# A change to a kernel

A Trainium2 kernel in raw Bass. Each change is traced through the code before it is run; then its result is given, and at the end why.

## The inputs

From the reference program:

~~~python
D_MODEL = 1024
BATCH = 1
SEQ = 256
DEPTH = 2
D_FF = 2816
NORM_EPS = 1e-6
N_BRANCH = 3
RW_HEADS = 8
RW_HEAD_DIM = 64
RW_WIDTH = RW_HEADS * RW_HEAD_DIM
RW_DECAY_RANK = 64
RW_ICL_RANK = 64
RW_VRES_RANK = 32
RW_GATE_RANK = 128
RW_GN_EPS = 64e-5
CV_CHANNELS = 512
CONV_TAPS = 31
CV_LN_EPS = 1e-5
MLA_HEADS = 8
MLA_Q_RANK = 384
MLA_KV_RANK = 256
MLA_NOPE = 64
MLA_ROPE = 32
MLA_QK = MLA_NOPE + MLA_ROPE
MLA_V = 64
ROPE_THETA = 10000.0
Q_BLOCK = 128
RW_COLS = 3 * RW_WIDTH + 2 * RW_DECAY_RANK + 2 * RW_ICL_RANK + RW_GATE_RANK
CV_COLS = 2 * CV_CHANNELS
MLA_COLS = MLA_Q_RANK + MLA_KV_RANK + MLA_ROPE
GATE_COLS = N_BRANCH * D_MODEL
N_IN = RW_COLS + CV_COLS + MLA_COLS + GATE_COLS
kernel_name = 'hybrid_rwkv7_conformer_mla_encoder'
~~~

The reference program's inputs, by name, type and shape:

~~~text
x: float32 [1, 256, 1024]
positions: int32 [1, 256]
norm_ffn1: float32 [2, 1024]
ffn1_w1: float32 [2, 1024, 2816]
ffn1_w3: float32 [2, 1024, 2816]
ffn1_w2: float32 [2, 2816, 1024]
norm_mix: float32 [2, 1024]
w_in: float32 [2, 1024, 6688]
rw_mu: float32 [2, 1920]
rw_w0: float32 [2, 2, 512]
rw_w_up: float32 [2, 2, 64, 512]
rw_a0: float32 [2, 2, 512]
rw_a_up: float32 [2, 2, 64, 512]
rw_g_up: float32 [2, 128, 512]
rw_k_k: float32 [2, 512]
rw_k_a: float32 [2, 512]
rw_r_k: float32 [2, 8, 64]
rw_v0: float32 [1, 512]
rw_v_down: float32 [1, 1024, 32]
rw_v_up: float32 [1, 32, 512]
rw_gn_g: float32 [2, 512]
rw_gn_b: float32 [2, 512]
rw_w_branch: float32 [2, 512, 1024]
cv_dw_w: float32 [2, 31, 512]
cv_dw_b: float32 [2, 512]
cv_ln_g: float32 [2, 512]
cv_ln_b: float32 [2, 512]
cv_w_branch: float32 [2, 512, 1024]
mla_q_norm: float32 [2, 384]
mla_w_uq: float32 [2, 384, 768]
mla_kv_norm: float32 [2, 256]
mla_w_ukv: float32 [2, 256, 1024]
mla_qk_q_g: float32 [2, 96]
mla_qk_k_g: float32 [2, 96]
mla_w_branch: float32 [2, 512, 1024]
w_o: float32 [2, 1024, 1024]
norm_ffn2: float32 [2, 1024]
ffn2_w1: float32 [2, 1024, 2816]
ffn2_w3: float32 [2, 1024, 2816]
ffn2_w2: float32 [2, 2816, 1024]
~~~

## The kernel

This version passes the check below. Parts that the changes do not touch are left out, as marked.

~~~python
import numpy as np
from contextlib import ExitStack
import concourse.bass as bass
import concourse.mybir as mybir
F = mybir.dt.float32
R = mybir.dt.float32r
BF = mybir.dt.bfloat16
ALU = mybir.AluOpType
ACT = mybir.ActivationFunctionType
AX = mybir.AxisListType
P = 128
D = 1024
S = 256
DEPTH = 2
FF = 2816
KC = D // P
NFF = FF // P
NT = S // P
C = 64
NCH = S // C
H = 8
HD = 64
RW = H * HD
RC = RW // P
CV = 512
TAPS = 31
HALF = TAPS // 2
QR, KVR, ROPE, NOPE = 384, 256, 32, 64
QK = NOPE + ROPE
QC, KVC = QR // P, KVR // P
NORM_EPS, GN_EPS, LN_EPS = 1e-6, 64e-5, 1e-5
DECAY = float(np.exp(-0.5))
SCALE = float(QK) ** -0.5
LEVELS = 6
N_RW, N_VD, N_MLA, N_CV = 15, 1, 6, 8
T_FFN1 = 0
T_MLA = T_FFN1 + 3 * NFF
T_CV = T_MLA + N_MLA
T_RW = T_CV + N_CV
T_VD = T_RW + N_RW
T_BR = T_VD + N_VD
# ... lines 42 to 47 left out
TILES = -(-T_END // RAW) * RAW
DOWN_ENDS = [((c + 1) * NFF - 1) // KC for c in range(KC)]
# ... lines 50 to 58 stand in the diff
NV = 0
for _name, _n in (("norm_ffn1", KC), ("norm_mix", KC), ("norm_ffn2", KC), ("mu", N_RW), ("w0", 2 * RC),
                  ("a0", 2 * RC), ("k_k", RC), ("k_a", RC), ("r_k", RC), ("v0", RC), ("gn_g", RC),
                  ("gn_b", RC), ("cv_b", RC), ("ln_g", RC), ("ln_b", RC), ("q_norm", QC),
                  ("kv_norm", KVC), ("qk_q_n", 1), ("qk_q_r", 1), ("qk_k_n", 1), ("qk_k_r", 1), ("cv_w", RC * TAPS), ("keep", 1),
# ... lines 64 to 78 left out
    for _ in range(n):
# ... lines 80 to 84 left out
def constants():
# ... lines 86 to 127 left out
    sc = np.ones((P, 2, S))
# ... lines 129 to 135 left out
    put("eps", np.tile(np.array([NORM_EPS, GN_EPS, LN_EPS, 0.0]), (P, 1)))
    return c, masks
PIECES = KC
PAIRS = RC
# ... lines 140 to 149 stand in the diff
class Filling:
    def __init__(self, plan, work, unit):
        self.plan, self.work, self.unit, self.points = plan, work, unit, list(plan)
        self.pieces, self.done = 0, 0
    def at(self, point, lag=0):
        assert self.points.pop(0) == point, point
        self.pieces += self.plan[point]
        while self.done < self.pieces // self.unit - lag:
            next(self.work)
            self.done += 1
# ... lines 160 to 164 left out
class Steps:
# ... lines 166 to 168 left out
    def mark(self, key):
        self.n += 1
        assert key not in self.now, key
        self.now[key] = self.n
        return self.sem, 1
    def at(self, key):
        if self.known is None:
            return self.sem, 1
        total, values = self.known[self.name]
        return self.sem, self.layer * total + values[key]
    def counted(self):
        return self.n, self.now
def program(nc, x, pos, stream, vecs, cst_in, msk_in, lora, wuq_in, wukv_in, out, known):
    ctx = ExitStack()
    with ctx:
        def sb(name, shape, dt=F):
            return ctx.enter_context(nc.sbuf_tensor(name, shape, dt))
        def sem(name):
# ... lines 187 to 193 stand in the diff
        h_hi, h_lo = h[:, :, 0, :], h[:, :, 1, :]
        hx_hi, hx_lo = hx[:, :, 0, :], hx[:, :, 1, :]
        u_hi, u_lo = hx[:, 0:RC, 0, :], hx[:, 0:RC, 1, :]
        c_hi, c_lo = hx[:, RC:KC, 0, :], hx[:, RC:KC, 1, :]
# ... lines 198 to 207 left out
        with nc.sbuf_tensor("gg", [P, NFF, 2, S], R) as gg:
            pass
        arena = sb("arena", [P, ARENA])
        banks = ctx.enter_context(nc.psum_tensor("banks", [P, 8, 512], F))
        bank = [banks[:, i, :] for i in range(8)]
        def view(at, *shape):
            n = int(np.prod(shape))
            assert at + n <= ARENA, (at, shape)
            v = arena[:, at:at + n]
            if len(shape) == 2:
                v = v.rearrange("p (a b) -> p a b", b=shape[1])
            elif len(shape) == 3:
                v = v.rearrange("p (a b c) -> p a b c", b=shape[1], c=shape[2])
            elif len(shape) == 4:
                v = v.rearrange("p (a b c d) -> p a b c d", b=shape[1], c=shape[2], d=shape[3])
            return v
        Q1 = RC * S
# ... lines 225 to 229 left out
        M0 = 6 * Q1 + 16
# ... lines 231 to 235 left out
        ang = view(F1, 4, S)
        g_s, g_f = view(F1 + 6 * S, 2, S), view(F1 + 8 * S, 2, S)
# ... lines 238 to 248 stand in the diff
        qr, kro = view(MB + 2 * Q1, 2, S), view(MB + 2 * Q1 + 2 * S, 2, S)
        kr0, krt = view(MB + 3 * Q1, S), view(MB + 3 * Q1 + S, S)
        qrt = view(MB + 3 * Q1 + 2 * S, 2, S)
        kn_sq, qn_sq = view(MB + 4 * Q1, PAIRS, S), view(ARENA - 2 * Q1, PAIRS, S)
        qr_sq, kr_sq = view(ARENA - Q1, 2, S), view(ARENA - Q1 + 2 * S, S)
        vm = view(MB + 6 * Q1, NT, RW)
        prob = [view(o, 2, NT, S) for o in (MB + 4 * Q1, ARENA - 2 * Q1)]
        probT = [view(o, 2, NT, S) for o in (MB + 5 * Q1, ARENA - Q1)]
        rn8 = view(MB + 7 * Q1, 2, S)
        wuq = view(MB + 7 * Q1 + 2 * S, QC, H * QK)
        W2 = MB + 7 * Q1 + 2 * S + QC * H * QK
# ... lines 260 to 269 stand in the diff
        vt = view(ARENA - RC * S, NT, RW)
        kr = view(M0 + 4 * Q1, RC, NT, 2, P)
        bt = view(M0 + 6 * Q1, RC, S)
        kt = view(M0 + 7 * Q1, RC, S)
        tk = view(M0 + 8 * Q1, 3, NT, RW)
# ... lines 275 to 289 left out
        def cc(name, n, at=0, rows=P):
            o = CST[name] + at
            return cst[0:rows, o:o + n]
        def vv(name, i=0, a=0, b=P):
            o = VEC[name] + i
            return vec_t[a:b, o:o + 1]
# ... lines 296 to 317 left out
        vec = Steps(sem("vector_step"), "vec", known)
        act = Steps(sem("scalar_step"), "act", known)
        ten = Steps(sem("tensor_step"), "ten", known)
        poo = Steps(sem("pool_step"), "poo", known)
        out_done = sem("out_done")
        settles = sem("settles")
        def settled(eng):
            eng.sem_inc(settles, 1)
# ... lines 326 to 333 left out
        def _(sp):
# ... lines 335 to 347 left out
                sp.wait_ge(vec.sem, 1 if known is None else (DEPTH - 1) * known["vec"][0] +
                           known["vec"][1][("residual", 1, m)])
# ... lines 350 to 352 left out
        def _(pool):
# ... lines 354 to 356 left out
            def first_norm(base):
                for c in range(1, KC - 1):
# ... lines 359 to 362 left out
                    nc.gpsimd.tensor_tensor(fsq[:, 0, :], fsq[:, 0, :], fsq[:, c, :], ALU.add).then_inc(first_sums, 1)
            def norm(i):
                for c in range(1, KC - 1):
                    pool.wait_ge(*act.at(("squares", i, c)))
                    if c > 1:
                        pool.wait_ge(*poo.at(("sums", i, c - 1)))
                    settled(pool)
                    nc.gpsimd.tensor_tensor(fsq[:, 0, :], fsq[:, 0, :], fsq[:, c, :], ALU.add)\
                        .then_inc(*poo.mark(("sums", i, c)))
# ... lines 372 to 377 left out
            pool.dma_start(lo_w[:, :, :], lora[L]).then_inc(lora_in, 16)
# ... lines 379 to 382 left out
            settled(pool)
            for c in range(KC):
                nc.gpsimd.tensor_tensor(fsq[:, c, :], xT[:, c, :], rstd[:, 1, :], ALU.mult)\
                    .then_inc(*poo.mark(("x normed", c)))
            pool.wait_ge(*vec.at(("h lo", KC - 1)))
# ... lines 388 to 416 stand in the diff
            first_norm(L + 1)
            loop.__exit__(None, None, None)
# ... lines 419 to 424 left out
        def _(pe):
# ... lines 426 to 463 left out
            def ffn(f, tile0):
                t0 = L * TILES + tile0
# ... lines 466 to 524 left out
            def branch_pieces(order, b, bank0, nb, hi, lo):
                t0 = T_BR + order * (RC + KC)
# ... lines 527 to 552 left out
            def fill_r():
                pe.wait_ge(*act.at(("column", T_VD - 1)))
# ... lines 555 to 561 stand in the diff
            fa.at("latent squares")
            pe.wait_ge(*act.at("latent squares"))
            for a, b, o in ((0, QC, 0), (QC, QC + KVC, S)):
                for c in range(a, b):
                    m = TE.matmul(bank[0][:, o:o + S], cc("ones", P), sq_lat[:, c, :], start=c == a, stop=c == b - 1)
            m.then_inc(*ten.mark("latent norms"))
            fa.at("latents normed")
            pe.wait_ge(*vec.at("latents normed"))
# ... lines 570 to 588 left out
            pe.wait_ge(*vec.at("k rotary weighted"))
# ... lines 590 to 685 left out
            pe.wait_ge(*act.at("key squares"))
            for j in range(RC):
                m = TE.matmul(bank[4][0:H, 0:S], cc("es", H, j * SUMS), tA[:, j, :], start=j == 0, stop=j == RC - 1)
            m.then_inc(*ten.mark("key sums"))
# ... lines 690 to 696 left out
            pe.wait_ge(*vec.at("key inverse"))
            for j in range(RC):
                for e in range(2):
                    m = TE.matmul(bank[2 + j // 2][HD * e:HD * e + HD, (j % 2) * S:(j % 2 + 1) * S],
# ... lines 701 to 720 stand in the diff
            m.then_inc(*ten.mark("vt"))
            for d in range(2):
# ... lines 723 to 729 left out
                for b0, col in ((0, 0), (2, 1)):
                    for c in range(RC):
                        m = TE.matmul(bank[b0 + c // 2][:, (c % 2) * S:(c % 2 + 1) * S],
                                      lo_w[HD * d:HD * d + HD, col, c * P:(c + 1) * P],
# ... lines 734 to 740 stand in the diff
                if d == 0:
                    pe.wait_ge(*vec.at("kk"))
                pe.wait_ge(*act.at(("icl", d)))
                pe.wait_ge(*act.at(("sw", d)))
# ... lines 745 to 750 stand in the diff
                        m.then_inc(*ten.mark(("tk", d, q)))
                fr.at(("tk", d))
                pe.wait_ge(*act.at(("tk", d, 5)))
                for q in QUADS:
# ... lines 755 to 767 left out
                    m.then_inc(*ten.mark(("pairs", d, q)))
# ... lines 769 to 773 left out
                    m.then_inc(*ten.mark(("turned pairs", d, q)))
# ... lines 775 to 921 left out
        def _(sc):
            SE = nc.scalar
            def hi(L, m):
# ... lines 925 to 985 left out
            def h_round(c):
                sc.wait_ge(*poo.at(("x normed", c)))
                SE.mul(h_hi[:, c, :], fsq[:, c, :], vv("norm_mix", c)).then_inc(*act.mark(("h hi", c)))
# ... lines 989 to 997 left out
            def fill_a():
                for n in range(T_CV, T_BR):
                    src = bank[6 + (n - T_RW) % 2]
                    used(n)
                    if n < T_RW:
                        if (n - T_CV) % 2:
                            c = (n - T_CV) // 2
                            if c >= 2:
                                sc.wait_ge(*vec.at(("glu", c - 2)))
                            SE.activation(gs[:, c % 2, :], bank[6 + c % 2][:, S:2 * S], ACT.Sigmoid)\
                                .then_inc(*act.mark(("column", n)))
                    elif n < T_VD:
                        i = n - T_RW
                        sc.wait_ge(*(vec.at(("mixed", i - 4) if i >= 4 else "pp edges")))
                        SE.copy(pp[:, i % 4, 1:S + 1], src[:, 0:S]).then_inc(*act.mark(("column", n)))
                    else:
# ... lines 1014 to 1021 stand in the diff
                for c in range(0, KC, 2):
                    n = t0 + 3 * (c // 2)
                    hi(L, n + HL)
                    if order == 2:
                        hi(L, n + 1 + HL)
                    yield
                    for e in range(2):
# ... lines 1029 to 1031 left out
                        else:
                            sc.wait_ge(*vec.at(("glu", RC + back)))
                        used(n + 2 if order == 2 else n + 1 + e)
                        SE.activation(gs[:, e, :], bank[bank0 + (c + e) % nb][:, S:2 * S], ACT.Sigmoid)\
                            .then_inc(*act.mark(("gate", b, c + e)))
                        if order < 2 or e == 1:
                            hi(L, n + 1 + e + HL)
                        yield
# ... lines 1040 to 1061 stand in the diff
            SE.activation(sq_lat, lat, ACT.Square).then_inc(*act.mark("latent squares"))
            sc.wait_ge(*vec.at(("latent", N_MLA - 1)))
            SE.activation(kr_sq, rope_in, ACT.Square)
            fa.at("latent squares")
            sc.wait_ge(*ten.at("latent norms"))
            SE.activation(nrm[:, 0, :], bank[0][:, 0:S], ACT.Sqrt, bias=cc("eps", 1, 0), scale=1.0 / QR)
            SE.activation(nrm[:, 1, :], bank[0][:, S:2 * S], ACT.Sqrt, bias=cc("eps", 1, 0), scale=1.0 / KVR)\
                .then_inc(*act.mark("latent rms"))
            fa.at("latents normed")
            pairs = lambda b: bank[b].rearrange("p (j t) -> p j t", j=2)
            for g in range(2):
                sc.wait_ge(*ten.at(("k", g)))
                SE.copy(kn[:, 2 * g:2 * g + 2, :], pairs(2 + g)).then_inc(*act.mark(("k", g)))
            sc.wait_ge(*act.at(("k", 1)))
            SE.activation(kn_sq, kn, ACT.Square).then_inc(*act.mark("k squares"))
            sc.wait_ge(*ten.at("q rotary"))
            SE.copy(qr, pairs(0)).then_inc(*act.mark("q rotary"))
            sc.wait_ge(*act.at("q rotary"))
            SE.activation(qr_sq, qr, ACT.Square)
            for g in range(2):
                sc.wait_ge(*ten.at(("q", g)))
                SE.copy(qn[:, 2 * g:2 * g + 2, :], pairs(4 + g)).then_inc(*act.mark(("q", g)))
            sc.wait_ge(*act.at(("q", 1)))
            SE.activation(qn_sq, qn, ACT.Square).then_inc(*act.mark("q squares"))
            for t in range(NT):
                sc.wait_ge(*ten.at(("v", t)))
                SE.copy(vm[:, t, :], bank[1 + t][:, :]).then_inc(*act.mark(("v", t)))
# ... lines 1089 to 1091 left out
            SE.activation(rn8[0:2 * SUMS, 0, :], bank[0][0:2 * SUMS, 0:S], ACT.Sqrt, bias=cc("eps", 1, 0, 2 * SUMS),
                          scale=1.0 / QK).then_inc(*act.mark("rms"))
# ... lines 1094 to 1096 left out
            def exps(p):
# ... lines 1098 to 1101 left out
                for i in range(2 * NT):
                    e, t = i // NT, i % NT
                    SE.activation(prob[p % 2][:, e, t, :], bank[e][:, t * S:(t + 1) * S], ACT.Exp,
                                  bias=mx[:, p % 2, i:i + 1], scale=SCALE, accum_out=mx[:, p % 2, 4 + i:5 + i])\
                        .then_inc(*act.mark(("exp", p, i)))
            def u_round(j):
                sc.wait_ge(*ten.at(("attended", j)))
                SE.copy(u_hi[:, j, :], bank[4 + j % 2][:, 0:S]).then_inc(*act.mark(("u hi", 2, j)))
            exps(0)
            fa.at("scored", 1)
            for p in range(PAIRS):
# ... lines 1113 to 1117 left out
                for e in range(2):
                    sc.wait_ge(*ten.at(("probT", p, e)))
                    SE.copy(probT[p % 2][:, e, :, :], bank[2 + e][:, :].rearrange("p (b t) -> p b t", b=2))\
                        .then_inc(*act.mark(("probT", p, e)))
# ... lines 1122 to 1130 stand in the diff
            sc.wait_ge(*vec.at(("mixed", N_RW - 1)))
            SE.activation(wag[:, 0, :], wag[:, 0, :], ACT.Tanh).then_inc(*act.mark("wag tanh"))
            SE.activation(wag[:, 2, :], wag[:, 2, :], ACT.Sigmoid).then_inc(*act.mark("wag"))
            fr.at("key sums")
            sc.wait_ge(*ten.at("key sums"))
            SE.activation(rn_rw[0:H, 0, :], bank[4][0:H, 0:S], ACT.Sqrt).then_inc(*act.mark("key rms"))
            SE.preload_act_table(ACT.Sigmoid)
            fr.at("key inverse")
            sc.wait_ge(*ten.at("nu"))
            for c in range(RC):
                m = SE.activation(tB[:, c, :], bank[c // 2][:, (c % 2) * S:(c % 2 + 1) * S], ACT.Sigmoid,
# ... lines 1142 to 1168 stand in the diff
                    sc.wait_ge(*ten.at(("pq", 0, 1)))
                else:
                    sc.wait_ge(*vec.at("values"))
                    sc.wait_ge(*vec.at("kk"))
                sc.wait_ge(*ten.at(("lora", d, 0)))
                for c in range(RC):
                    m = SE.activation(tA[:, c, :], bank[c // 2][:, (c % 2) * S:(c % 2 + 1) * S], ACT.Sigmoid,
                                      bias=vv("w0", d * RC + c))
                m.then_inc(*act.mark(("sw", d)))
                sc.wait_ge(*ten.at(("lora", d, 1)))
                for c in range(RC):
                    m = SE.activation(tB[:, c, :], bank[2 + c // 2][:, (c % 2) * S:(c % 2 + 1) * S], ACT.Sigmoid,
                                      bias=vv("a0", d * RC + c))
                m.then_inc(*act.mark(("icl", d)))
                SE.preload_act_table(ACT.Exp)
                sc.wait_ge(*vec.at(("before", d)))
                SE.activation(tA, tC_, ACT.Exp, scale=-DECAY).then_inc(*act.mark(("w", d)))
                SE.activation(tD, tD, ACT.Exp, scale=-DECAY).then_inc(*act.mark(("wx", d)))
                sc.wait_ge(*act.at(("w", d)))
# ... lines 1188 to 1200 stand in the diff
                    SE.copy(slots(gv, q), bank[3 * q]).then_inc(*act.mark(("gv", d, q)))
                for q in QUADS:
                    sc.wait_ge(*ten.at(("x", d, q)))
                    SE.copy(slots(xs, q), bank[3 * q + 1]).then_inc(*act.mark(("x", d, q)))
                    sc.wait_ge(*ten.at(("y", d, q)))
                    SE.mul(slots(ys, q), bank[3 * q + 2], -1.0).then_inc(*act.mark(("y", d, q)))
# ... lines 1207 to 1210 left out
            sc.wait_ge(*vec.at("gn centred"))
            SE.activation(tB, osum, ACT.Square).then_inc(*act.mark("gn squares"))
            sc.wait_ge(*ten.at("gn sums"))
            SE.activation(rn_rw[0:H, 1, :], bank[4][0:H, 0:S], ACT.Sqrt, bias=cc("eps", 1, 1, H), scale=1.0 / HD)\
                .then_inc(*act.mark("gn rms"))
            used(T_BR + RC + KC - 1)
            for c in range(RC):
                sc.wait_ge(*vec.at(("rw out", c)))
                SE.copy(u_hi[:, c, :], osum[:, c, :]).then_inc(*act.mark(("u hi", 0, c)))
# ... lines 1220 to 1222 left out
            for c in range(KC):
                sc.wait_ge(*vec.at(("merge", 0, KC - 1)))
                used(T_WO - 1)
                SE.copy(h_hi[:, c, :], merged[:, c, :]).then_inc(*act.mark(("m hi", c)))
# ... lines 1227 to 1234 left out
        def _(ve):
            V = nc.vector
            TT, TS, STT = V.tensor_tensor, V.tensor_scalar, V.scalar_tensor_tensor
# ... lines 1238 to 1309 left out
            def ffn(f, tile0):
# ... lines 1311 to 1314 left out
                def glu(j):
# ... lines 1316 to 1394 left out
            def fill_a():
                for n in range(T_CV, T_BR):
# ... lines 1397 to 1399 left out
                    if n < T_RW and (n - T_CV) % 2:
# ... lines 1401 to 1403 left out
                        TT(upad[:, c, HALF:HALF + S], gs[:, c % 2, :], bank[6 + c % 2][:, 0:S], ALU.mult)\
                            .then_inc(*vec.mark(("glu", c)))
# ... lines 1406 to 1408 left out
            def branch_tiles(order, b, bank0, nb):
                t0 = T_BR + order * (RC + KC)
                for c in range(0, KC, 2):
# ... lines 1412 to 1416 left out
                    for e in range(2):
# ... lines 1418 to 1423 left out
                        else:
                            TT(gs[:, e, :], gs[:, e, :], y, ALU.mult).then_inc(*vec.mark(("gated", b, c + e)))
                            ve.wait_ge(*vec.at(("gated", b, c + e)))
                            TT(merged[:, c + e, :], merged[:, c + e, :], gs[:, e, :], ALU.add)\
                                .then_inc(*vec.mark(("merge", b, c + e)))
                        if order < 2 or e == 1:
                            lo(L, n + 1 + e + HL)
                        yield
# ... lines 1432 to 1441 stand in the diff
                        m = TS(cvo[:, c, :], src, vv("cv_w", c * TAPS), vv("cv_b", c), ALU.mult, ALU.add)
                    else:
                        ve.wait_ge(*vec.at(("conv", c, t - 1)))
                        m = STT(cvo[:, c, :], src, vv("cv_w", c * TAPS + t), cvo[:, c, :], ALU.mult, ALU.add)
                    m.then_inc(*vec.mark(("conv", c, t)))
# ... lines 1447 to 1449 left out
            ve.wait_ge(*act.at("latent rms"))
            V.reciprocal(nrm[:, :, :], nrm[:, :, :]).then_inc(*vec.mark("latent inverse"))
            ve.wait_ge(*vec.at("latent inverse"))
# ... lines 1453 to 1456 left out
            m.then_inc(*vec.mark("latents normed"))
            fa.at("latents normed")
            ve.wait_ge(*vec.at(("latent", N_MLA - 1)))
            ve.wait_ge(*act.at("latent squares"))
# ... lines 1461 to 1475 stand in the diff
            ve.wait_ge(*ten.at("k rotary spread"))
            ve.wait_ge(*vec.at("k rotated"))
            TT(kro, pairs(3), kr0.unsqueeze(1).broadcast_to([P, 2, S]), ALU.mult).then_inc(*vec.mark("k rotary normed"))
            for g in range(2):
                ve.wait_ge(*ten.at(("k spread", g)))
                STT(kn[:, 2 * g:2 * g + 2, :], kn[:, 2 * g:2 * g + 2, :], vv("qk_k_n"), pairs(4 + g), ALU.mult, ALU.mult)\
                    .then_inc(*vec.mark(("k normed", g)))
            two = lambda a: a[:, :].unsqueeze(1).broadcast_to([P, 2, S])
            ve.wait_ge(*ten.at("q turned"))
            TT(qrt, pairs(1), two(sinT), ALU.mult).then_inc(*vec.mark("q sine part"))
            TT(qr, qr, two(cosT), ALU.mult).then_inc(*vec.mark("q cosine part"))
            ve.wait_ge(*vec.at("q cosine part"))
            TT(qr, qr, qrt, ALU.add).then_inc(*vec.mark("q rotated"))
            for g in range(2):
                ve.wait_ge(*ten.at(("q spread", g)))
                STT(qn[:, 2 * g:2 * g + 2, :], qn[:, 2 * g:2 * g + 2, :], vv("qk_q_n"), pairs(2 - 2 * g),
                    ALU.mult, ALU.mult).then_inc(*vec.mark(("q normed", g)))
# ... lines 1493 to 1501 left out
            def pair_probs(p):
                ve.wait_ge(*act.at(("exp", p, 3)))
                V.reciprocal(mx[:, p % 2, 4:8], mx[:, p % 2, 4:8]).then_inc(*vec.mark(("invsum", p)))
                ve.wait_ge(*vec.at(("invsum", p)))
                a = prob[p % 2].rearrange("p e t k -> p (e t) k")
                TT(a, a, mx[:, p % 2, 4:8].unsqueeze(2).broadcast_to([P, 4, S]), ALU.mult).then_inc(*vec.mark(("prob", p)))
            def u_rest(j):
# ... lines 1509 to 1514 stand in the diff
            for p in range(PAIRS):
                if p + 1 < PAIRS:
                    pair_max(p + 1)
                fa.at(("pair", p), 1)
                if p + 1 < PAIRS:
                    pair_probs(p + 1)
# ... lines 1521 to 1539 stand in the diff
            for b in range(2):
                m = TT(kk[:, 2 * b:2 * b + 2, :], kk[:, 2 * b:2 * b + 2, :],
# ... lines 1542 to 1550 stand in the diff
            ve.wait_ge(*vec.at("v share"))
            STT(v_, tC_, vv("keep"), v_, ALU.mult, ALU.add).then_inc(*vec.mark("values"))
            ve.wait_ge(*vec.at("values"))
            TT(tD, v_, vfirst[:, :, :], ALU.subtract).then_inc(*vec.mark("first difference"))
# ... lines 1555 to 1575 stand in the diff
            for d in range(2):
                ve.wait_ge(*act.at(("sw", d)))
                if d == 0:
                    ve.wait_ge(*vec.at("first values"))
# ... lines 1580 to 1586 left out
                TT(tD, tC_, tA, ALU.subtract).then_inc(*vec.mark(("before", d)))
# ... lines 1588 to 1590 left out
                V.tensor_copy(wch, tA.rearrange("p c (n e) -> p c n e", e=C)[:, :, :, edge]).then_inc(*vec.mark(("wch", d)))
                ve.wait_ge(*act.at(("wx", d)))
                TT(kr_kk, by_tile(kk), by_tile(tD), ALU.mult).then_inc(*vec.mark(("kr", d)))
# ... lines 1594 to 1598 left out
                ve.wait_ge(*vec.at(("kr", d)))
# ... lines 1600 to 1604 left out
                STT(tD, tD, 1.0, k_, ALU.add, ALU.mult).then_inc(*vec.mark(("kdir", d)))
                ve.wait_ge(*vec.at(("kdir", d)))
                if d == 0:
                    V.tensor_copy(kds, tD).then_inc(*vec.mark("kds 0"))
                else:
# ... lines 1610 to 1615 stand in the diff
                m1 = msk[:, M1 + d * 2 * C:M1 + (d + 1) * 2 * C].rearrange("p (i n) -> p i n", i=2)
                one = cc("ident64", C)
                for q in QUADS:
                    quad = slice(4 * q, 4 * q + 4)
                    ve.wait_ge(*ten.at(("pairs", d, q)))
# ... lines 1621 to 1625 left out
                    ve.wait_ge(*ten.at(("turned pairs", d, q)))
# ... lines 1627 to 1642 left out
                for lv in range(1, LEVELS):
# ... lines 1644 to 1650 left out
                    for q in QUADS:
                        i = 0 if lv < LEVELS - 1 else 1
                        ve.wait_ge(*ten.at(("mz", d, q, lv)))
                        m4 = mn[:, i:, 4 * q:4 * q + 4].rearrange("p i x t n -> p i (x t n)")
# ... lines 1655 to 1660 stand in the diff
                    w = kr[:, 2 * q:2 * q + 2].rearrange("p j t i (e n) -> p (j t) i e n", e=2)[:, :, 1]
                    w = w.rearrange("p x e n -> p e x n")
                    TT(w, w, half(0), ALU.subtract).then_inc(*vec.mark(("rx", d, q)))
                    w = by_chunk(osum.rearrange("p j (c n) -> p j c n", n=C), q)
                    if d == 0:
                        V.tensor_copy(w, half(1)).then_inc(*vec.mark(("o", d, q)))
                    else:
                        TT(w, w, half(1), ALU.add).then_inc(*vec.mark(("o", d, q)))
                fr.at(("o", d))
                for q in QUADS:
# ... lines 1671 to 1673 left out
                    TT(by_chunk(ptr, q), one.unsqueeze(1).unsqueeze(1).broadcast_to([P, 2, 4, C]),
                       pq[:, :, :, 0, :], ALU.subtract).then_inc(*vec.mark(("ptr", d, q)))
# ... lines 1676 to 1769 left out
def laid_out(inputs):
# ... lines 1771 to 1776 left out
    lora = np.zeros((DEPTH, P, 4 * RW), f)
    wuq = np.zeros((DEPTH, P, QC * H * QK), f)
    wukv = np.zeros((DEPTH, P, KVC * H * 128), f)
    for l in range(DEPTH):
        r = max(l - 1, 0)
        T = stream[l * TILES:(l + 1) * TILES]
        for f_, t0 in (("ffn1", T_FFN1), ("ffn2", T_FFN2)):
# ... lines 1784 to 1801 left out
        for order, b in enumerate(BRANCH_ORDER):
            t0 = T_BR + order * (RC + KC)
# ... lines 1804 to 1812 left out
        def put(name, v, at=0):
# ... lines 1814 to 1848 left out
def kernel(**inputs):
# ... lines 1850 to 1858 left out
    _, known = build(None)
    nc, _ = build(known)
# ... lines 1861 to 1863 left out
~~~

## The check

Each version is built for the chip and then run in the instruction-level simulator with its race detector on. The run must end, and the outputs must be finite and agree with the reference within bounds. A version can fail by a data race, a semaphore race, a deadlock, NaN or inf, wrong values, a read of memory that it has not written, or a refusal by the build. The simulator fills memory that was never written with NaN and refuses most reads of bytes that still belong to an earlier tile. The race detector takes semaphore waits and drains, with what follows from them, as order. Queue order serves between TensorE's matmuls and transposes, except in the row-tile case below; on another engine it does not order a compute instruction's write after an earlier compute instruction's read, whatever the distance. It also counts as data races, when nothing orders them, two engines on one PSUM bank and 32-partition quadrant, reads included; two matmuls from different row tiles of one tiling mode into one bank and quadrant; and two Pool instructions in which different Q7 cores both read or both write the same 16 partitions, the cores being counted from each operand's start partition. A wait on an engine's compute instruction covers its earlier compute instructions. Most reads of SBUF or PSUM bytes last written under another tensor's name are refused, padding included.

## Change 1, to the kernel above

~~~diff
--- before.py
+++ after.py
@@ -50,9 +50,8 @@
 ROPE_AT = 2
 assert RAW == HL
 SUMS = 32
-CONV_VE, CONV_SE, CONV_POOL = 0, (1, 2), 3
-CONV_TAPS = [(t, c) for t in range(1, TAPS) for c in CONV_SE]
-CONV_SLOTS = 4
+CONV_TAPS = [(t, c) for c in (0, 3) for t in range(TAPS)]
+CONV_POOL = sorted([(t, c) for t in range(TAPS) for c in (1, 2)], key=lambda a: a[0] + (0, 12)[a[1] - 1])
 BRANCH_ORDER = (2, 1, 0)
 RW_COLS, CV_COLS, MLA_COLS = 1920, 1024, 672
 VEC = {}
@@ -140,10 +139,10 @@
 FILL_A = {"latent squares": 12, "latents normed": 24, "squares": 20, "inverse": 10, "turned": 12, "scored": 20}
 for _p in range(PAIRS):
     FILL_A.update({("pair", _p): 8, ("turned pair", _p): 6, ("mixed pair", _p): 9 + _p % 2})
-FILL_R = {"key sums": 8, "key inverse": 8, "values": 8, "cv mean": 8, "cv var": 8}
+FILL_R = {"key sums": 8, "key inverse": 8, "values": 8}
 for _d in range(2):
-    FILL_R.update({("lora", _d): 8, ("kr", _d): 26, ("tk", _d): 6, ("pairs", _d, 0): 9, ("pairs", _d, 1): 9,
-                   ("x", _d): 6, ("o", _d): 4})
+    FILL_R.update({("lora", _d): (14, 8)[_d], ("kr", _d): (36, 26)[_d], ("tk", _d): (5, 6)[_d], ("pairs", _d, 0): 9,
+                   ("pairs", _d, 1): (8, 9)[_d], ("x", _d): (8, 6)[_d], ("o", _d): 4})
     FILL_R.update({("state", _d, i): n for i, n in enumerate((4, 2, 2))})
 assert sum(FILL_A.values()) == PIECES * (T_BR - T_CV)
 assert sum(FILL_R.values()) == PIECES * 2 * (RC + KC)
@@ -187,7 +186,10 @@
             return ctx.enter_context(nc.semaphore(name))
         xT = sb("xT", [P, KC, S])
         h = sb("h", [P, KC, 2, S], R)
+        with nc.sbuf_tensor("cvx", [P, KC, 2, S], F) as cvx:
+            pass
         hx = sb("hx", [P, KC, 2, S], R)
+        cvo, cv_sq = cvx[:, RC:KC, 1, :], cvx[:, RC:KC, 0, :]
         raw = sb("raw", [P, RAW, D])
         whi = sb("whi", [P, HL, D], R)
         wlo = sb("wlo", [P, HL, D], R)
@@ -238,11 +240,9 @@
         pos_i = view(F1 + 10 * S, S)
         lat = view(M0, QC + KVC, S)
         rope_in = view(M0 + 5 * S, S)
-        UP0 = M0 + 6 * S
-        upad = view(UP0, RC, S + TAPS - 1)
-        CVO = UP0 + RC * (S + TAPS - 1)
-        cvo = view(CVO, RC, S)
-        MB = CVO + Q1
+        MB = M0 + 6 * S + RC * (S + TAPS - 1) + Q1
+        upad = view(MB - RC * (S + TAPS - 1), RC, S + TAPS - 1)
+        cv_st = view(M0 + 2 * Q1, 2, S)
         nrm = view(MB + 4 * Q1, 2, S)
         sq_lat = view(MB + 5 * Q1, QC + KVC, S)
         qn, kn = view(MB, PAIRS, S), view(MB + Q1, PAIRS, S)
@@ -260,10 +260,7 @@
         assert F1 + 11 * S <= MB + 7 * Q1 + 2 * S
         wukv = view(W2, KVC, H * (NOPE + 64))
         mx = view(W2 + 2048, 2, 8)
-        cv_tmp = view(W2 + 2048 + 16, CONV_SLOTS + 2, S)
-        cv_own = cv_tmp[:, CONV_SLOTS:CONV_SLOTS + 2, :]
-        cv_sq = view(MB, RC, S)
-        cv_st = view(MB + Q1, 3, S)
+        cv_tmp = cv_st
         kk = view(M0, RC, S)
         kds = view(M0 + Q1, RC, S)
         osum = view(M0 + 2 * Q1, RC, S)
@@ -388,29 +385,46 @@
             settled(pool)
             nc.gpsimd.memset(upad[:, :, 0:HALF], 0.0).then_inc(*poo.mark("pad left"))
             nc.gpsimd.memset(upad[:, :, HALF + S:], 0.0).then_inc(*poo.mark("pad right"))
-            pool.wait_ge(*vec.at(("glu", CONV_POOL)))
-            pool.wait_ge(*poo.at("pad right"))
+            for n, (t, c) in enumerate(CONV_POOL):
+                w, sl = vv("cv_w", c * TAPS + t), upad[:, c, t:t + S]
+                if t == 0:
+                    pool.wait_ge(*vec.at(("glu", c)))
+                    pool.wait_ge(*poo.at("pad right"))
+                    settled(pool)
+                    nc.gpsimd.tensor_scalar(cvo[:, c, :], sl, w, vv("cv_b", c), ALU.mult, ALU.add)\
+                        .then_inc(*poo.mark(("conv", c, t)))
+                    continue
+                if n > 2:
+                    pool.wait_ge(*poo.at(("conv", *CONV_POOL[n - 2][::-1])))
+                    settled(pool)
+                nc.gpsimd.tensor_scalar(cv_tmp[:, n % 2, :], sl, w, None, ALU.mult).then_inc(*poo.mark(("tap", c, t)))
+                pool.wait_ge(*poo.at(("tap", c, t)))
+                settled(pool)
+                nc.gpsimd.tensor_tensor(cvo[:, c, :], cvo[:, c, :], cv_tmp[:, n % 2, :], ALU.add)\
+                    .then_inc(*poo.mark(("conv", c, t)))
+            pool.wait_ge(*act.at("cv mean"))
             settled(pool)
-            own = CONV_POOL
-            nc.gpsimd.tensor_scalar(cvo[:, own, :], upad[:, own, 0:S], vv("cv_w", own * TAPS), vv("cv_b", own),
-                                    ALU.mult, ALU.add).then_inc(*poo.mark(("conv", own, 0)))
-            for t in range(1, TAPS):
-                if t > 2:
-                    pool.wait_ge(*poo.at(("conv", own, t - 2)))
-                    settled(pool)
-                nc.gpsimd.tensor_scalar(cv_own[:, t % 2, :], upad[:, own, t:t + S], vv("cv_w", own * TAPS + t), None, ALU.mult)\
-                    .then_inc(*poo.mark(("tap", own, t)))
-                for c in CONV_SE:
-                    pool.wait_ge(*act.at(("tap", t, c)))
-                    if t > 1:
-                        pool.wait_ge(*poo.at(("conv", c, t - 1)))
-                    settled(pool)
-                    nc.gpsimd.tensor_tensor(cvo[:, c, :], cvo[:, c, :], cv_tmp[:, CONV_TAPS.index((t, c)) % CONV_SLOTS, :],
-                                            ALU.add).then_inc(*poo.mark(("conv", c, t)))
-                pool.wait_ge(*poo.at(("tap", own, t)))
+            for c in range(RC):
+                nc.gpsimd.tensor_tensor(cvo[:, c, :], cvo[:, c, :], cv_st[:, 0, :], ALU.subtract)\
+                    .then_inc(*poo.mark(("cv centred", c)))
+            pool.wait_ge(*vec.at("cv inverse"))
+            pool.wait_ge(*act.at("cv squares"))
+            pool.wait_ge(*poo.at(("cv centred", RC - 1)))
+            settled(pool)
+            for c in range(RC):
+                nc.gpsimd.tensor_tensor(cvo[:, c, :], cvo[:, c, :], cv_st[:, 1, :], ALU.mult)\
+                    .then_inc(*poo.mark(("cv normed", c)))
+            for c in range(RC):
+                pool.wait_ge(*act.at(("cv weighted", c)))
                 settled(pool)
-                nc.gpsimd.tensor_tensor(cvo[:, own, :], cvo[:, own, :], cv_own[:, t % 2, :], ALU.add)\
-                    .then_inc(*poo.mark(("conv", own, t)))
+                nc.gpsimd.tensor_tensor(cvo[:, c, :], cvo[:, c, :], cv_sq[:, c, :], ALU.mult)\
+                    .then_inc(*poo.mark(("cv act", c)))
+            for c in range(RC):
+                pool.wait_ge(*act.at(("u hi", 1, c)))
+                pool.wait_ge(*poo.at(("cv act", c)))
+                settled(pool)
+                nc.gpsimd.tensor_tensor(c_lo[:, c, :], cvo[:, c, :], c_hi[:, c, :].bitcast(F), ALU.subtract)\
+                    .then_inc(*poo.mark(("u", 1, c)))
             norm(2)
             pool.wait_ge(*vec.at(("hx lo", 2, KC - 1)))
             pool.dma_start(vec_t[:, :], vecs[L + 1]).then_inc(vec_in, 16)
@@ -555,7 +569,7 @@
                 pe.wait_ge(*act.at(("column", T_VD)))
                 pe.wait_ge(*vec.at(("u", 2, RC - 1)))
                 yield from branch_pieces(0, 2, 6, 2, u_hi, u_lo)
-                pe.wait_ge(*vec.at(("u", 1, RC - 1)))
+                pe.wait_ge(*poo.at(("u", 1, RC - 1)))
                 yield from branch_pieces(1, 1, 6, 2, c_hi, c_lo)
             fa = Filling(FILL_A, fill_a(), 1)
             fr = Filling(FILL_R, fill_r(), 1)
@@ -701,20 +715,8 @@
                                   picked(2 * j + e, HD), rn_rw[0:H, 0, :], start=True, stop=True)
             m.then_inc(*ten.mark("key spread"))
             fr.at("values")
-            pe.wait_ge(*vec.at(("conv", CONV_VE, TAPS - 1)))
-            pe.wait_ge(*poo.at(("conv", CONV_POOL, TAPS - 1)))
+            pe.wait_ge(*vec.at("values"))
             pe.wait_ge(*act.at("key rms"))
-            for c in range(RC):
-                m = TE.matmul(bank[4][:, 0:S], cc("ones", P), cvo[:, c, :], start=c == 0, stop=c == RC - 1)
-            m.then_inc(*ten.mark("cv mean"))
-            fr.at("cv mean")
-            pe.wait_ge(*act.at("cv squares"))
-            for c in range(RC):
-                m = TE.matmul(bank[5][:, 0:S], cc("ones", P), cv_sq[:, c, :], start=c == 0, stop=c == RC - 1)
-            m.then_inc(*ten.mark("cv var"))
-            fr.at("cv var")
-            pe.wait_ge(*vec.at("values"))
-            pe.wait_ge(*act.at("cv rms"))
             for t in range(NT):
                 for c in range(RC):
                     m = TE.transpose(bank[4 + t][:, c * P:(c + 1) * P], v_[:, c, t * P:(t + 1) * P], ident)
@@ -734,7 +736,18 @@
                                       wag[HD * d:HD * d + HD, col, :], start=True, stop=True)
                     m.then_inc(*ten.mark(("lora", d, col)))
                 fr.at(("lora", d))
+                if d == 0:
+                    pe.wait_ge(*vec.at(("conv", *CONV_TAPS[-1][::-1])))
+                    pe.wait_ge(*poo.at(("conv", *CONV_POOL[-1][::-1])))
+                    for c in range(RC):
+                        m = TE.matmul(bank[4][:, 0:S], cc("ones", P), cvo[:, c, :], start=c == 0, stop=c == RC - 1)
+                    m.then_inc(*ten.mark("cv mean"))
                 fr.at(("kr", d))
+                if d == 0:
+                    pe.wait_ge(*act.at("cv squares"))
+                    for c in range(RC):
+                        m = TE.matmul(bank[5][:, 0:S], cc("ones", P), cv_sq[:, c, :], start=c == 0, stop=c == RC - 1)
+                    m.then_inc(*ten.mark("cv var"))
                 pe.wait_ge(*vec.at(("kr", d)))
                 pe.wait_ge(*vec.at(("bt", d)))
                 pe.wait_ge(*vec.at(("kt", d)))
@@ -745,6 +758,8 @@
                 for i in range(3):
                     for t in range(NT):
                         q = i * NT + t
+                        if d == 0 and q == 5:
+                            pe.wait_ge(*act.at("cv rms"))
                         for c in range(RC):
                             src = (kr[:, c, t, 0, :], bt[:, c, t * P:(t + 1) * P], kt[:, c, t * P:(t + 1) * P])[i]
                             m = TE.transpose(bank[q][:, c * P:(c + 1) * P], src, ident)
@@ -1014,8 +1029,6 @@
                         sc.wait_ge(*vec.at(("mixed", N_RW - 1)))
                         SE.copy(wag[0:32, 3, :], src[0:32, 0:S]).then_inc(*act.mark(("column", n)))
                     hi(L, n + HL)
-                    if n >= T_RW:
-                        conv(2)
                     yield
             def branch_tiles(order, b, bank0, nb):
                 t0 = T_BR + order * (RC + KC)
@@ -1040,22 +1053,6 @@
             def fill_r():
                 yield from branch_tiles(0, 2, 6, 2)
                 yield from branch_tiles(1, 1, 6, 2)
-            taps = list(CONV_TAPS)
-            def conv(count):
-                for _ in range(min(count, len(taps))):
-                    n = len(CONV_TAPS) - len(taps)
-                    t, c = taps.pop(0)
-                    if n == 0:
-                        sc.wait_ge(*poo.at("pad right"))
-                        sc.wait_ge(*vec.at(("glu", RC - 1)))
-                        for i in CONV_SE:
-                            SE.activation(cvo[:, i, :], upad[:, i, 0:S], ACT.Identity, bias=vv("cv_b", i),
-                                          scale=vv("cv_w", i * TAPS)).then_inc(*act.mark(("tap", 0, i)))
-                    if n >= CONV_SLOTS:
-                        t0, c0 = CONV_TAPS[n - CONV_SLOTS]
-                        sc.wait_ge(*poo.at(("conv", c0, t0)))
-                    SE.mul(cv_tmp[:, n % CONV_SLOTS, :], upad[:, c, t:t + S], vv("cv_w", c * TAPS + t))\
-                        .then_inc(*act.mark(("tap", t, c)))
             fa = Filling(FILL_A, fill_a(), PIECES)
             fr = Filling(FILL_R, fill_r(), PIECES)
             sc.wait_ge(*vec.at(("latent", QC + KVC - 1)))
@@ -1122,9 +1119,7 @@
                 fa.at(("turned pair", p), 1)
                 u_round(p)
                 fa.at(("mixed pair", p), 1)
-                conv(5)
             fa.finish()
-            conv(len(taps))
             sc.wait_ge(*vec.at("key scaled"))
             SE.activation(tA, kk, ACT.Square).then_inc(*act.mark("key squares"))
             SE.preload_act_table(ACT.Sigmoid)
@@ -1142,27 +1137,10 @@
                                   bias=vv("v0", c))
             m.then_inc(*act.mark("nu"))
             fr.at("values")
-            sc.wait_ge(*ten.at("cv mean"))
-            SE.mul(cv_st[:, 0, :], bank[4][:, 0:S], 1.0 / CV).then_inc(*act.mark("cv mean"))
-            sc.wait_ge(*vec.at(("cv centred", RC - 1)))
-            SE.activation(cv_sq, cvo, ACT.Square).then_inc(*act.mark("cv squares"))
-            fr.at("cv mean")
-            sc.wait_ge(*ten.at("cv var"))
-            SE.activation(cv_st[:, 1, :], bank[5][:, 0:S], ACT.Sqrt, bias=cc("eps", 1, 2), scale=1.0 / CV)\
-                .then_inc(*act.mark("cv rms"))
-            SE.preload_act_table(ACT.Sigmoid)
-            fr.at("cv var")
             sc.wait_ge(*ten.at("vt"))
             for t in range(NT):
                 m = SE.copy(vt[:, t, :], bank[4 + t][:, :])
             m.then_inc(*act.mark("vt"))
-            for c in range(RC):
-                sc.wait_ge(*vec.at(("cv normed", c)))
-                SE.activation(cv_sq[:, c, :], cvo[:, c, :], ACT.Sigmoid, bias=vv("ln_b", c))\
-                    .then_inc(*act.mark(("cv sigmoid", c)))
-            for c in range(RC):
-                sc.wait_ge(*vec.at(("cv act", c)))
-                SE.copy(c_hi[:, c, :], cvo[:, c, :]).then_inc(*act.mark(("u hi", 1, c)))
             for d in range(2):
                 if d:
                     sc.wait_ge(*vec.at(("qw", 0, 1)))
@@ -1188,13 +1166,35 @@
                 SE.activation(tC_, tC_, ACT.Exp, scale=DECAY).then_inc(*act.mark(("winv", d)))
                 SE.preload_act_table(ACT.Sigmoid)
                 fr.at(("lora", d))
+                if d == 0:
+                    sc.wait_ge(*ten.at("cv mean"))
+                    SE.mul(cv_st[:, 0, :], bank[4][:, 0:S], 1.0 / CV).then_inc(*act.mark("cv mean"))
+                    sc.wait_ge(*poo.at(("cv centred", RC - 1)))
+                    SE.activation(cv_sq, cvo, ACT.Square).then_inc(*act.mark("cv squares"))
                 fr.at(("kr", d))
+                if d == 0:
+                    SE.preload_act_table(ACT.Sqrt)
+                    sc.wait_ge(*ten.at("cv var"))
+                    SE.activation(cv_st[:, 1, :], bank[5][:, 0:S], ACT.Sqrt, bias=cc("eps", 1, 2), scale=1.0 / CV)\
+                        .then_inc(*act.mark("cv rms"))
+                    SE.preload_act_table(ACT.Sigmoid)
                 for q in range(6):
                     sc.wait_ge(*ten.at(("tk", d, q)))
                     SE.copy(tk[:, q // NT, q % NT, :], bank[q][:, :]).then_inc(*act.mark(("tk", d, q)))
                 fr.at(("tk", d))
                 for q in QUADS:
                     fr.at(("pairs", d, q))
+                if d == 0:
+                    for c in range(RC):
+                        sc.wait_ge(*poo.at(("cv normed", c)))
+                        SE.activation(cv_sq[:, c, :], cvo[:, c, :], ACT.Sigmoid, bias=vv("ln_b", c), scale=vv("ln_g", c))\
+                            .then_inc(*act.mark(("cv sigmoid", c)))
+                        sc.wait_ge(*act.at(("cv sigmoid", c)))
+                        SE.activation(cvo[:, c, :], cvo[:, c, :], ACT.Identity, bias=vv("ln_b", c), scale=vv("ln_g", c))\
+                            .then_inc(*act.mark(("cv weighted", c)))
+                    for c in range(RC):
+                        sc.wait_ge(*poo.at(("cv act", c)))
+                        SE.copy(c_hi[:, c, :], cvo[:, c, :]).then_inc(*act.mark(("u hi", 1, c)))
                 slots = lambda a, q: a[:, 4 * q:4 * q + 4].rearrange("p x t n -> p (x t n)")
                 for q in QUADS:
                     sc.wait_ge(*ten.at(("gv", d, q)))
@@ -1432,10 +1432,9 @@
             def fill_r():
                 yield from branch_tiles(0, 2, 6, 2)
                 yield from branch_tiles(1, 1, 6, 2)
-            taps = list(range(TAPS))
+            taps = list(CONV_TAPS)
             def conv(count):
-                c = CONV_VE
-                for t in [taps.pop(0) for _ in range(min(count, len(taps)))]:
+                for t, c in [taps.pop(0) for _ in range(min(count, len(taps)))]:
                     src = upad[:, c, t:t + S]
                     if t == 0:
                         ve.wait_ge(*vec.at(("glu", c)))
@@ -1461,15 +1460,18 @@
             TS(krt, rope_in, vv("qk_k_r"), None, ALU.mult).then_inc(*vec.mark("k rotary weighted"))
             ve.wait_ge(*vec.at("k rotary weighted"))
             TT(kr0, krt, cosT[:, :], ALU.mult).then_inc(*vec.mark("k cosine part"))
+            conv(12)
             ve.wait_ge(*ten.at("k turned"))
             ve.wait_ge(*vec.at("k cosine part"))
             TT(krt, bank[3][:, 0:S], sinT[:, :], ALU.mult).then_inc(*vec.mark("k sine part"))
             ve.wait_ge(*vec.at("k sine part"))
             TT(kr0, kr0, krt, ALU.add).then_inc(*vec.mark("k rotated"))
             fa.at("squares")
+            conv(6)
             ve.wait_ge(*act.at("rms"))
             V.reciprocal(rn8[0:2 * SUMS, 0, :], rn8[0:2 * SUMS, 0, :]).then_inc(*vec.mark("inverse"))
             fa.at("inverse")
+            conv(2)
             pairs = lambda b: bank[b].rearrange("p (j t) -> p j t", j=2)
             ve.wait_ge(*ten.at("q rotary spread"))
             STT(qr, qr, vv("qk_q_r"), pairs(1), ALU.mult, ALU.mult).then_inc(*vec.mark("q rotary normed"))
@@ -1509,6 +1511,7 @@
                 ve.wait_ge(*act.at(("u hi", 2, j)))
                 TT(u_lo[:, j, :], bank[4 + j % 2][:, 0:S], u_hi[:, j, :].bitcast(F), ALU.subtract)\
                     .then_inc(*vec.mark(("u", 2, j)))
+            conv(4)
             pair_max(0)
             pair_probs(0)
             fa.at("scored", 1)
@@ -1521,19 +1524,19 @@
                 fa.at(("turned pair", p), 1)
                 u_rest(p)
                 fa.at(("mixed pair", p), 1)
-                conv(2)
+                conv(4)
             fa.finish()
-            conv(len(taps))
             for c in range(RC):
                 m = TS(kk[:, c, :], k_[:, c, :], vv("k_k", c), None, ALU.mult)
             m.then_inc(*vec.mark("key scaled"))
+            conv(8)
             fr.at("key sums")
             ve.wait_ge(*act.at("key rms"))
             TS(rn_rw[0:H, 0, :], rn_rw[0:H, 0, :], 1e-12, None, ALU.max).then_inc(*vec.mark("key floor"))
             ve.wait_ge(*vec.at("key floor"))
             V.reciprocal(rn_rw[0:H, 0, :], rn_rw[0:H, 0, :]).then_inc(*vec.mark("key inverse"))
             fr.at("key inverse")
-            ve.wait_ge(*poo.at(("conv", CONV_POOL, TAPS - 1)))
+            assert not taps
             TT(tC_, vfirst[:, :, :], v_, ALU.subtract).then_inc(*vec.mark("v difference"))
             ve.wait_ge(*ten.at("key spread"))
             ve.wait_ge(*vec.at("key scaled"))
@@ -1542,9 +1545,6 @@
                        bank[2 + b][:, :].rearrange("p (c t) -> p c t", c=2), ALU.mult)
             m.then_inc(*vec.mark("kk"))
             fr.at("values")
-            ve.wait_ge(*act.at("cv mean"))
-            for c in range(RC):
-                TT(cvo[:, c, :], cvo[:, c, :], cv_st[:, 0, :], ALU.subtract).then_inc(*vec.mark(("cv centred", c)))
             ve.wait_ge(*act.at("nu"))
             ve.wait_ge(*vec.at("v difference"))
             TT(tC_, tC_, tB, ALU.mult).then_inc(*vec.mark("v share"))
@@ -1555,21 +1555,6 @@
             ve.wait_ge(*vec.at("first difference"))
             STT(vfirst[:, :, :], tD, vv("first"), vfirst[:, :, :], ALU.mult, ALU.add)\
                 .then_inc(*vec.mark("first values"))
-            fr.at("cv mean")
-            ve.wait_ge(*act.at("cv rms"))
-            V.reciprocal(cv_st[:, 2, :], cv_st[:, 1, :]).then_inc(*vec.mark("cv inverse"))
-            ve.wait_ge(*vec.at("cv inverse"))
-            fr.at("cv var")
-            for c in range(RC):
-                STT(cvo[:, c, :], cvo[:, c, :], vv("ln_g", c), cv_st[:, 2, :], ALU.mult, ALU.mult)\
-                    .then_inc(*vec.mark(("cv normed", c)))
-            for c in range(RC):
-                ve.wait_ge(*act.at(("cv sigmoid", c)))
-                STT(cvo[:, c, :], cvo[:, c, :], vv("ln_b", c), cv_sq[:, c, :], ALU.add, ALU.mult)\
-                    .then_inc(*vec.mark(("cv act", c)))
-            for c in range(RC):
-                ve.wait_ge(*act.at(("u hi", 1, c)))
-                TT(c_lo[:, c, :], cvo[:, c, :], c_hi[:, c, :].bitcast(F), ALU.subtract).then_inc(*vec.mark(("u", 1, c)))
             kr_kk = kr[:, :, :, 0, :]
             kr_r = kr[:, :, :, 1, :]
             by_tile = lambda a: a.rearrange("p c (t q) -> p c t q", t=NT)
@@ -1610,6 +1595,9 @@
                     TT(kds, kds, tD, ALU.add).then_inc(*vec.mark("kds 1"))
                 TT(kt, tD, tC_, ALU.mult).then_inc(*vec.mark(("kt", d)))
                 fr.at(("kr", d))
+                if d == 0:
+                    ve.wait_ge(*act.at("cv rms"))
+                    V.reciprocal(cv_st[:, 1, :], cv_st[:, 1, :]).then_inc(*vec.mark("cv inverse"))
                 ve.wait_ge(*vec.at(("kt", d)))
                 fr.at(("tk", d))
                 tm = msk[:, d * 2 * C:(d + 1) * 2 * C].unsqueeze(1).unsqueeze(1).broadcast_to([P, 4, NT, 2 * C])
@@ -1655,6 +1643,8 @@
                         TT(m4, m4, banks[:, 3 * q + 1 + i:3 * q + 3, :], ALU.subtract)\
                             .then_inc(*vec.mark(("mn", d, q, lv)))
                 fr.at(("x", d))
+                if d == 0:
+                    ve.wait_ge(*poo.at(("cv normed", RC - 1)))
                 for q in QUADS:
                     ve.wait_ge(*ten.at(("o", d, q)))
                     half = lambda n: banks[:, 3 * q:3 * q + 2, n * S:(n + 1) * S].rearrange("p e (x n) -> p e x n", n=C)
~~~

### Trace

1. Hunks in order.
- Constants: V takes channels 0 and 3, 62 taps; Pool takes 1 and 2.
- `FILL_R` loses two points and is resized.
- `cvx` is made and released before `hx`; `cvo` and `cv_sq` become its upper half.
- `upad` moves up by Q1. `cv_st` and `cv_tmp` share M0+2*Q1.
- Pool gets the conv loop, centring, norming, the final product and `c_lo`.
- TE: "cv mean" (bank 4) and "cv var" (bank 5) move into d == 0, and q == 5 gains a wait.
- ACT: the conv is removed and the norm steps move. V: more conv calls, `assert not taps`, the reciprocal in place, and a wait before `osum`.

2. Do the plans still add up? `FILL_R` is 24 + (14+36+5+9+8+8+4+8 = 92) + (8+26+6+9+9+6+4+8 = 76) = 192 = 8·2·12, so the assert holds. Branch 1 begins after 96 pieces. At ("pairs",0,1) the count is 24+14+36+5+9+8 = 96. `at` calls `next` exactly 96 times, so the wait on poo ("u",1,3) is met only at ("x",0).

3. Is that wait reachable? ACT issues its sigmoid, weighted and `u hi` work before the gv copies, and Pool needs those. "cv inverse" needs act "cv rms", which needs ten "cv var", which needs act "cv squares", then poo "cv centred", act "cv mean" and ten "cv mean". Each sits earlier on its own queue than its user. V waits on "cv rms" after fr.at kr, and TE and ACT reach theirs without V work later than that. No cycle appears.

4. Pool order. Keys are t for c=1 and t+12 for c=2. Trips 0..11 are (0..11, c=1), n=12 is (0,2), n=13 is (12,1), n=14 is (1,2), and the last, n=61, is (30,2). n=1 writes slot 1 and n=2 slot 0, both free. n=3 waits conv n=1 before reusing slot 1. n=13 waits ("conv",1,11), the last user of slot 1. n=14 waits n=12, which covers n=10, the last user of slot 0. Is `cvo` read after its last add? The wait on the tap just issued covers every earlier Pool compute instruction, conv n-1 included. The Trainium skill's GPSIMD page warns about cross-core reads after consecutive Pool instructions. These operands keep the same partitions, and waits exist anyway. The final key ("conv",2,30) covers channel 1 also.

5. Overlap of `cvx` and `hx`: same shape and size. `cvo[c]` equals the bytes of `c_lo[c]` and `cv_sq[c]` those of `c_hi[c]`. Is any byte read under the wrong name? `cvo` is written by t=0 as `cvx` and read as `cvx`. ACT writes `c_hi[c]` after ("cv act",c), which has read `cv_sq[c]`. Pool then reads `cvo[c]` and writes `c_lo[c]` over it, element for element. TE reads `c_hi` and `c_lo` only after poo ("u",1,3). The attention outputs use `hx[:, 0:RC]`, which is disjoint. FFN1 reads of `hx` precede the column matmuls on TE, whose results the glu needs; both conv engines wait for a glu.

6. Arena. `lat` ends at M0+5S, `rope_in` at M0+6S, `cv_tmp` is M0+8S..10S, and `upad` is M0+10S up to MB = M0+14.47S. `kk` and `kds` end at M0+8S. `osum` is M0+8S..12S, covering `cv_st` and part of `upad`. Its first write now follows poo ("cv normed",3), which comes after all taps and both statistics. `cv_st` serves as mean only after TE has waited for the last Pool add. What else lives at M0+12S is left out, but old `cvo` held M0+10.47S..14.47S into the branch work.

7. The norm chain. ACT Square reads `cvo` before Pool norming: `act.at("cv squares")`. The sigmoid overwrites `cv_sq` after ACT waited for "cv var". The in-place Identity waits for the sigmoid. The product is (g·x+b)·sigmoid(g·x+b), as before with g folded differently. Pool touches no PSUM and all its operands are in SBUF.

8. V conv calls: 12+6+2+4+4·4+8 = 48 of 62. Would `assert not taps` fire? The 14 missing must come from calls in left-out lines. The old count also leaned on `conv(len(taps))`, so it decides nothing. Sixteen fill tiles from T_RW to T_BR with one tap each would give 64, but V's fill body is partly left out. This stays open. Glu order: by `conv(12)` the plan is 36 pieces, four tiles, so glu 0 and 1 exist. Channel 3 starts after tap 31, past the eighth tile.

9. Removed ACT block: its wait on poo "pad right" goes too. V now reads channel 0's left pad earlier, at `conv(12)`. V's printed lines wait only for glu. Whether glu waits for the pads is in left-out lines just before the multiply, so this is a second open point.

10. Bank 4. The vt transposes fill banks 4 and 5, and ACT copies them out. "cv mean" then writes bank 4 after the two conv waits only. Those conv waits do not imply act "vt". The icl and sw waits, which would, come later. The lora fill pieces 24..38 need weights rounded ahead, so they need not help. The seven left-out lines at the head of the d loop may hold a vt wait. For bank 5, "cv squares" follows vt on ACT, which closes it. For tk, q=4 follows `cv squares`, hence the mean's read, and q=5 has `pe.wait_ge(*act.at("cv rms"))`.

11. Weighing. Printed lines show no certain fault. Three points rest on unseen lines: the bank 4 reuse against the vt copy, the pad wait (both would be data races), and the tap count (a build refusal). The riskiest printed new access is Pool writing `c_lo` over `cvo` under the other name, closed by the wait on ("u hi",1,c) together with ("cv act",c). The forecast is a pass, with a data race as the main alternative.

Verdict before the run: it passes the check (chance of passing: 60 in 100).

### Result

The version passed the check. It also gave the right result on a Trainium2 chip.

## Why change 1 passed

A near version failed with a data race:

~~~text
RaceCondition: Single-core race (core 0)
WRITE(arena) without proper synchronization with prior op READ(arena) which is Pool instruction #158, but this WRITE is only synchronized with Pool instructions through #35.
Prior Instruction I-840 :  PL TensorTensor out=[dt.float32@cvx_set+3328:[[4096, 128], [1, 256]]] in=[dt.float32@cvx_set+3328:[[4096, 128], [1, 256]], dt.float32@arena_set+22168:[[27300, 128], [1, 256]]] op=AluOpType.add  update:S[pool_step]++1
[cut]
~~~

From that version to this one:

~~~diff
--- before.py
+++ after.py
@@ -261,5 +261,5 @@
         wukv = view(W2, KVC, H * (NOPE + 64))
         mx = view(W2 + 2048, 2, 8)
-        cv_tmp = view(W2 + 2048 + 16, 2, S)
+        cv_tmp = cv_st
         kk = view(M0, RC, S)
         kds = view(M0 + Q1, RC, S)
~~~

The most fragile choice is where Pool's conv scratch lives, because V's wait for Pool's last tap before "v difference" is gone, so Pool's taps may now run past the attention phase. Here `cv_tmp = cv_st` puts it at `view(M0 + 2 * Q1, 2, S)`, M0+8S to M0+10S: above `rope_in`, which ends at M0+6S, and below `upad`, which starts at M0+10S.

The next printed writers are ACT's "cv mean" in slot 0 and, later on the same queue, "cv rms" in slot 1. Both follow TE's wait `pe.wait_ge(*poo.at(("conv", *CONV_POOL[-1][::-1])))`, which covers every earlier Pool read. V's first `osum` write waits for `("cv normed", RC - 1)`.

The near version had `view(W2 + 2048 + 16, 2, S)`. With M0 = 6160, MB = 9864 and W2 = 19848, slot 1 starts at 22168, exactly the message's `arena_set+22168`. The output `cvx_set+3328` is 6·512+256, channel 2's `cvo`. So Pool #158 is a channel 2 add reading slot 1, while a later arena write was ordered only through Pool #35. The writer is cut and its view is not identifiable from the printed lines; likely a buffer of the next phase.

The deciding rule comes from the check and the message: reused bytes need a wait or an explicit drain that covers the earlier compute reader.

The trace in hindsight. Step 6 decided it: it places `cv_tmp` at "M0+8S..10S" and finds the mean written "only after TE has waited for the last Pool add". Step 4 closes reuse between the two slots. Recounted: 192 pieces, 96 before branch 1, the n = 12, 13, 14 and 61 trips, and 48 printed V taps all hold. 

Step 11 ranked the `c_lo` over `cvo` overlay as riskiest; the near run points to the scratch instead.

Steps 8, 9 and 10 rested on left-out lines. The pass settles all three for the checker: the taps run out before `assert not taps`, and neither the left pad nor bank 4 races. It does not show which lines order them. Step 6's doubt about M0+12S is settled likewise.

To carry over. When work moves to a slower engine or a later phase, compute the address range of its scratch and find the next writer of those bytes. Then check that this writer's waits cover the last scratch read.
